# A change to a kernel

A Trainium2 kernel in raw Bass. Each change is traced through the code before it is run; then its result is given, and at the end why.

## The inputs

From the reference program:

~~~python
D_MODEL = 1024
BATCH = 1
SEQ = 256
DEPTH = 2
DA_HEADS = 4
DA_HEAD_DIM = 64
DA_QK_WIDTH = DA_HEADS * 2 * DA_HEAD_DIM
DA_WIDTH = DA_HEADS * 2 * DA_HEAD_DIM
MLA_HEADS = 8
MLA_Q_RANK = 256
MLA_KV_RANK = 128
MLA_NOPE = 64
MLA_ROPE = 32
MLA_V = 64
MLA_QK = MLA_NOPE + MLA_ROPE
MLA_WIDTH = MLA_HEADS * MLA_V
SSM_D_INNER = D_MODEL
SSM_HEAD_DIM = 64
SSM_HEADS = SSM_D_INNER // SSM_HEAD_DIM
SSM_GROUPS = 4
SSM_STATE = 128
SSM_CONV = 4
SSM_CHUNK = 128
SSM_CONV_DIM = SSM_D_INNER + 2 * SSM_GROUPS * SSM_STATE
FFN_DIM = 2816
FFN_CONV = 3
REL_BUCKETS = 32
REL_MAX_DIST = 128
ROPE_THETA = 10000.0
Q_BLOCK = 128
EPS = 1e-6
_IN_SIZES = (DA_QK_WIDTH, DA_QK_WIDTH, DA_WIDTH, MLA_Q_RANK, MLA_KV_RANK, MLA_ROPE,
             SSM_D_INNER, SSM_CONV_DIM, SSM_HEADS, 3 * D_MODEL)
IN_COLS = sum(_IN_SIZES)
_IN_OFFSETS = tuple(int(v) for v in np.cumsum(_IN_SIZES)[:-1])
f32 = jnp.float32
DEPTH_2 = 1
HEAD_DIM = 64
MIX_WIDTH = D_MODEL
A_WIDTH = A_HEADS * HEAD_DIM
def setup_inputs(seed=0):
    out = dict(first_inputs(seed))
    for name, value in second_inputs(seed + 1).items():
        if name != "x":
            out[name + "_2"] = value
    return out
def setup_inputs(seed=0):
    import zlib
    import numpy as np
    out = dict(_drawn_inputs(seed))
    spreads = {}
    factors = {'norm_mix': 3.187,
     'da_q_norm': 8.0,
     'da_k_norm': 5.042,
     'da_subln': 3.604,
     'mla_q_a_norm': 6.997,
     'mla_kv_a_norm': 5.219,
     'mla_q_norm': 5.474,
     'mla_k_norm': 8.0,
     'ssm_conv_b': 3.344,
     'ssm_norm': 2.969,
     'q_norm_g_2': 7.758,
     'k_norm_g_2': 4.533,
     'out_norm_a_g_2': 25.531,
     'out_norm_b_g_2': 25.237,
     'router_group_b_2': 33.344,
     'router_expert_b_2': 51.016,
     'final_norm_g_2': 7.548,
     'norm2_g_2': 8.0}
    for name, (base, spread) in spreads.items():
        noise = np.random.default_rng([zlib.crc32(name.encode()), seed]).standard_normal(out[name].shape)
        drawn = base * np.exp(spread * noise) if base else spread * noise
        out[name] = __import__('jax').numpy.asarray(drawn.astype(out[name].dtype))
    for name, factor in factors.items():
        out[name] = (out[name] * factor).astype(out[name].dtype)
    return out
~~~

## The kernel

This version passes the check below. Parts that the changes do not touch are left out, as marked.

~~~python
from contextlib import ExitStack
import numpy as np
import concourse.bass as bass
from concourse import mybir
F32 = mybir.dt.float32
I32 = mybir.dt.int32
ALU = mybir.AluOpType
ACT = mybir.ActivationFunctionType
AX = mybir.AxisListType.X
P = 128
D = 1024
SEQ = 256
T = SEQ // P
KT = D // P
# ... lines 15 to 21 left out
SM_H, SM_D, SM_G, SM_N = 16, 64, 4, 128
FFN = 2816
FT = FFN // P
BUCKETS, MAX_DIST = 32, 128
LAM_INIT = [0.8 - 0.6 * float(np.exp(-0.3 * l)) for l in range(DEPTH)]
C_Q, C_K, C_V, C_ML = 0, 512, 1024, 1536
ML_W = Q_RANK + KV_RANK + ML_R
# ... lines 29 to 53 left out
V_FW, V_FB, V_ADA, V_NM, V_NF, V_SN, V_QA, V_KVA, V_SUB = 0, 132, 176, 224, 232, 240, 248, 250, 251
# ... lines 55 to 61 left out
        for at, x in ((V_FW, v["ffn_conv_w"][l]), (V_FB, v["ffn_conv_b"][l]), (V_ADA, v["ada_b"][l]), (V_NM, v["norm_mix"][l]),
                      (V_NF, v["norm_ffn"][l]), (V_SN, v["ssm_norm"][l]), (V_QA, v["mla_q_a_norm"][l]), (V_KVA, v["mla_kv_a_norm"][l]),
                      (V_SUB, v["da_subln"][l]), (V_SW, v["ssm_conv_w"][l]), (V_SB, v["ssm_conv_b"][l]),
                      (V_DQ, np.tile(v["da_q_norm"][l], 2)), (V_DK, np.tile(v["da_k_norm"][l], 2))):
            x = columns(x)
            vectors[:, X_COLS + 384 * l + at:X_COLS + 384 * l + at + x.shape[1]] = x
    for at, name in ((W_N1, "norm1_g_2"), (W_OA, "out_norm_a_g_2"), (W_OB, "out_norm_b_g_2"), (W_N2, "norm2_g_2"), (W_FN, "final_norm_g_2")):
# ... lines 69 to 83 left out
def shape_constants():
# ... lines 85 to 93 left out
    half = BUCKETS // 2
# ... lines 95 to 131 left out
PAIR_CHUNKS = 3 * AT_ONCE
# ... lines 133 to 148 left out
class Use:
    def __init__(self, names, first=(0, 0), free=(1, 1)):
        self.buf, self.full, self.turn = {}, {}, {}
        full, turn = list(first), list(free)
# ... lines 153 to 173 left out
def program(nc, a, consts, put_rows, out):
    ctx = ExitStack()
    with ctx:
        def sb(name, shape, dt=F32):
            return ctx.enter_context(nc.sbuf_tensor(name, [P] + shape, dt))[:]
        def sem(name):
            return ctx.enter_context(nc.semaphore(name))
        def bc(ap, axis, n):
            ap = ap.unsqueeze(axis)
            shape = list(ap.shape)
            shape[axis] = n
            return ap.to_broadcast(shape)
        def shaped(ap, *shape):
            if len(shape) == 1:
                return ap
            names = "abcd"[:len(shape)]
            return ap.rearrange(f"p ({' '.join(names)}) -> p {' '.join(names)}", **dict(zip(names, shape)))
# ... lines 191 to 215 left out
        zb = sb("zb", [T, D])
        yT = sb("yT", [8, SEQ])
        ysT = sb("ysT", [8, SEQ])
# ... lines 219 to 245 left out
        E = view(8192, 8, P)
        stT = view(9216, D)
        xe = view(10240, SM_H, SM_D)
# ... lines 249 to 289 left out
        S2 = [zb[:, i, :] for i in range(2)]
        PT2 = [shaped(yT[:, 4 * i:4 * i + 4, :].rearrange("p h n -> p (h n)"), 8, P) for i in range(2)]
        late = ysT.rearrange("p h n -> p (h n)")
# ... lines 293 to 301 left out
        h2t = shaped(zb.rearrange("p t n -> p (t n)"), T, D)
        xg = shaped(yT.rearrange("p h n -> p (h n)"), 2, KT, P)
        ygs = late[:, 1024:2048]
        fin = zb
        sqx2 = shaped(zb.rearrange("p t n -> p (t n)"), KT, SEQ)
        sqx3 = yT
        r = lambda at, *shape: shaped(late[:, 512 + at:512 + at + int(np.prod(shape))], *shape)
# ... lines 309 to 314 left out
        h = lambda at, *shape: shaped(spare[:, at:at + int(np.prod(shape))], *shape)
# ... lines 316 to 325 left out
        ss = sb("ss", [64])
        rs = sb("rs", [64])
# ... lines 328 to 334 left out
        dt = sb("dt", [T, SM_H])
        dtn = sb("dtn", [T, SM_H])
        da = sb("da", [T, SM_H])
        csb = sb("csb", [T, SM_H])
        ecs = sb("ecs", [T, SM_H])
        acc = [ctx.enter_context(nc.psum_tensor(f"acc{b}", [P, 1024], F32))[:] for b in range(2)]
        aux = ctx.enter_context(nc.psum_tensor("aux", [P, 1024], F32))[:]
        aux2 = ctx.enter_context(nc.psum_tensor("aux2", [P, 512], F32))[:]
        pmod = ctx.enter_context(nc.psum_tensor("pmod", [P, 512], F32))[:]
        three_banks = [aux[:, 0:512], aux[:, 512:1024], aux2]
# ... lines 345 to 365 left out
        s_full, s_max, p_exp, w_mix = (sem(n) for n in ("s_full", "s_max", "p_exp", "w_mix"))
        t_full, t_out, o_full, o_out = (sem(n) for n in ("t_full", "t_out", "o_full", "o_out"))
        oa_rt, oa_n, yaT_t, yaT_out = (sem(n) for n in ("oa_rt", "oa_n", "yaT_t", "yaT_out"))
        m_sq, m_ss, m_rt, m_n, mT_t, mT_out = (sem(n) for n in ("m_sq", "m_ss", "m_rt", "m_n", "mT_t", "mT_out"))
        ybT_t, ybT_out = sem("ybT_t"), sem("ybT_out")
        z_tanh, tap0, c_tanh, xb_ready = (sem(n) for n in ("z_tanh", "tap0", "c_tanh", "xb_ready"))
        xsT_t, xs_out, cs_full, cs_out, ecs_out = (sem(n) for n in ("xsT_t", "xs_out", "cs_full", "cs_out", "ecs_out"))
        bm_t, bm_out, cb_full, cb_out = (sem(n) for n in ("bm_t", "bm_out", "cb_full", "cb_out"))
# ... lines 374 to 380 stand in the diff
        a2_ss, a2_rt = sem("a2_ss"), sem("a2_rt")
        s2_full, s2_max, p2_exp, t3_full, t3_out, o2_full, o2_out = (
            sem(n) for n in ("s2_full", "s2_max", "p2_exp", "t3_full", "t3_out", "o2_full", "o2_out"))
        on_ss, on_n, oT_t, oT_out = (sem(n) for n in ("on_ss", "on_n", "oT_t", "oT_out"))
        h2_t, h2_out, lg_full, lg_sub, lg_exp, top_sub, top_exp = (
            sem(n) for n in ("h2_t", "h2_out", "lg_full", "lg_sub", "lg_exp", "top_sub", "top_exp"))
        og_ready, pos_full, routed = sem("og_ready"), sem("pos_full"), sem("routed")
        pm_ready, gx_full, gx_out, pt_full, pt_out = (sem(n) for n in ("pm_ready", "gx_full", "gx_out", "pt_full", "pt_out"))
# ... lines 389 to 402 left out
        def layer_source(name, l):
            def rows_of(w, c0, c1, r0=0, r1=D):
                n = (r1 - r0) // P
                return w[l:l + 1, r0:r1, c0:c1].rearrange("l (k p) n -> p (l k) n", p=P), n * (c1 - c0), n
# ... lines 407 to 416 left out
            if name[:2] in ("ga", "gb", "gc"):
                c = C_G + D * "abc".index(name[1]) + 512 * int(name[2])
# ... lines 419 to 423 left out
            if name == "ba":
                return [rows_of(a["w_branch_a"], 0, D, 0, 512)]
            if name == "bb":
                return [rows_of(a["w_branch_b"], 0, D, 0, 512)]
# ... lines 428 to 430 left out
            if name[:2] == "dn":
                i = int(name[2:])
                return [rows_of(a["ffn_w_down"], 0, D, 512 * i, min(512 * i + 512, FFN))]
            raise ValueError(name)
        @block.sync
        def _(sp):
# ... lines 437 to 441 left out
            for i, (l, name) in enumerate(CHUNKS):
# ... lines 443 to 447 left out
                if name == "ml":
                    dst = shaped(ring[:, s, 0:8 * (ML_W + SM_H)], 8, ML_W + SM_H)
                    w = a["w_in"][l:l + 1].rearrange("l (k p) n -> p (l k) n", p=P)
                    sp.dma_start(dst[:, :, 0:ML_W], w[:, :, C_ML:C_ML + ML_W]).then_inc(landed[s], 16)
                    sp.dma_start(dst[:, :, ML_W:], w[:, :, C_DT:C_DT + SM_H]).then_inc(landed[s], 16)
# ... lines 453 to 458 left out
                else:
                    at = 0
                    for src, size, k in layer_source(name, l):
                        sp.dma_start(shaped(ring[:, s, at:at + size], k, size // k), src).then_inc(landed[s], 16)
                        at += size
# ... lines 464 to 478 left out
            for i, name in enumerate(MID_CHUNKS):
# ... lines 480 to 484 left out
                w, c0, c1 = {"m_qa": ("w_in_2", 0, 512), "m_kva": ("w_in_2", 512, 768), "m_qb": ("w_in_2", 768, 1280),
                             "m_kb": ("w_in_2", 1280, 1792), "m_vb": ("w_in_2", 1792, 2304),
                             "m_wo0": ("w_out_2", 0, 512), "m_wo1": ("w_out_2", 512, 1024)}[name]
                sp.dma_start(shaped(ring[:, s, 0:KT * (c1 - c0)], KT, c1 - c0),
                             a[w].rearrange("l (k p) n -> p (l k) n", p=P)[:, :, c0:c1]).then_inc(landed[s], 16)
# ... lines 490 to 516 left out
        def _(pe):
            def transposes(ins_outs, signal):
                for src, dst in ins_outs:
                    n = src.shape[0]
                    last = pe.transpose(dst, src, ident[0:n, 0:n])
                last.then_inc(signal, 1)
# ... lines 523 to 534 left out
            def ada_sum(i, signal, value):
                pe.wait_ge(signal, value)
                part = partial_of(i)
# ... lines 538 to 567 left out
            for l in range(DEPTH):
# ... lines 569 to 572 left out
                def open_acc(use):
                    b = LU.buf[use]
                    pe.wait_ge(acc_free[b], l * LU.per_turn[b] + LU.turn[use])
# ... lines 576 to 599 left out
                def gate_pieces(name, first, last, fresh=None):
                    w = shaped(arrived(name), KT, 512)
                    if first == 0:
                        open_acc(name)
                    for j in range(first, last):
                        feature_piece(name, j, w, P * j, hT, fresh=fresh if j == 0 else None)
# ... lines 606 to 668 left out
                for n, filler in enumerate(("ga0", "ga1", "gb0")):
                    da_scores(n)
                    gate_pieces(filler, 0, 3)
                    pe.wait_ge(w_mix, l * 3 + n + 1)
                    prob_transposes(4)
                    gate_pieces(filler, 3, 4)
                    values(n, da_unit(n), 2 * DA_D, lambda h, k: va[:, k, 2 * DA_D * h:2 * DA_D * (h + 1)])
                gate_pieces("gb1", 0, 4)
# ... lines 677 to 681 left out
                for i in range(8):
                    if i >= 3:
                        pe.wait_ge(mT_out, 8 * l + i - 2)
                    src, t, h0 = (qb, kb)[i // 4], i // 2 % 2, 4 * (i % 2)
                    transposes([(src[:, t, h0 + h, :], three_banks[i % 3][0:ML_QK, P * h:P * h + P]) for h in range(4)], mT_t)
                pe.wait_ge(mT_out, 8 * l + 8)
                v_of = lambda h, k: kv[:, k, P * h + ML_N:P * h + P]
                for n in range(3):
                    ml_scores(n)
                    w = shaped(arrived(f"z{n}"), KT, 512) if n < 2 else shaped(arrived("ba"), 4, D)
# ... lines 692 to 704 left out
                gate_pieces("xbc0", 0, 4)
# ... lines 706 to 708 left out
                gate_pieces("xbc1", 0, 4)
                gate_pieces("xbc2", 0, 4)
# ... lines 711 to 716 left out
                gate_pieces("xbc3", 0, 4)
# ... lines 718 to 721 left out
                transposes([(xb[:, 8 + g, 0:P], aux2[:, P * g:P * g + P]) for g in range(SM_G)], bm_t)
                w = shaped(arrived("bb"), 4, D)
# ... lines 724 to 727 left out
                def cb(t):
                    for g in range(SM_G):
                        mm = pe.matmul(aux2[:, P * g:P * g + P], xb[:, 8 + g, P * t:P * t + P],
                                       xb[:, 12 + g, P * t:P * t + P], start=True, stop=True)
                    mm.then_inc(cb_full, 1)
                def decays(hc):
                    pe.wait_ge(tria_ready, 4 * l + hc + 1)
# ... lines 735 to 738 left out
                def diagonal(hc):
                    t, h0 = hc // 2, 8 * (hc % 2)
                    pe.wait_ge(m_ready, 4 * l + hc + 1)
                    if hc == 0 or hc == 2:
                        pe.wait_ge(cb_out, 2 * l + t + 1)
                    else:
                        pe.wait_ge(y_out, 4 * l + hc)
                    for h in range(8):
                        mm = pe.matmul(aux2[:, SM_D * h:SM_D * h + SM_D], E[:, h, :],
                                       xdt[:, t, SM_D * (h0 + h):SM_D * (h0 + h + 1)], start=True, stop=True)
                    mm.then_inc(y_full, 1)
# ... lines 750 to 757 left out
                diagonal(0)
                decays(1)
                gate_pieces("gc0", 0, 2)
                diagonal(1)
                for g in range(SM_G):
                    mm = pe.matmul(aux[:, SEQ * g:SEQ * g + SEQ], bmt[:, P * g:P * g + P],
                                   xe[:, 4 * g:4 * g + 4, :].rearrange("p h d -> p (h d)"), start=True, stop=True)
# ... lines 765 to 790 stand in the diff
                    for j in range(4):
                        feature_piece(f"bc{i}", j, w, P * j, ysT)
                ada(10)
                pe.wait_ge(merged, l + 1)
                for i in range(2):
                    w = shaped(arrived(f"wo{i}"), KT, 512)
                    open_acc(f"wo{i}")
                    for j in range(4):
# ... lines 799 to 802 left out
                for i in range(11):
                    gate_pieces(f"up{i}", 0, 4, fresh=2 * KT * l + KT if i == 0 else None)
                open_acc("dn0")
                pe.wait_ge(act_ready, 11 * l + 10)
                for i in range(6):
                    k0, k1 = 4 * i, min(4 * i + 4, FT)
                    w = shaped(arrived(f"dn{i}")[:, 0:D * (k1 - k0)], k1 - k0, D)
                    if i == 5:
                        pe.wait_ge(act_ready, 11 * l + 11)
                    for k in range(k0, k1):
                        for f in range(KT):
                            dst = (acc[LU.buf["dn0"]], aux)[f // 4][:, SEQ * (f % 4):SEQ * (f % 4) + SEQ]
                            mm = pe.matmul(dst, w[:, k - k0, P * f:P * f + P], act[:, k, :],
# ... lines 816 to 827 left out
            def mid_token_chunk(name, width):
                w = shaped(mid_arrived(name)[:, 0:KT * width], KT, width)
                b = MU.buf[name]
                pe.wait_ge(acc_free[b], MU.turn[name])
# ... lines 832 to 853 left out
            for i, src in enumerate((qb2, kb2)):
                pe.wait_ge(t2_out, 2 + i)
                pe.wait_ge(b2_n, 1)
                transposes([(src[:, t, P * j:P * j + P], aux[:, SEQ * j + P * t:SEQ * j + P * t + P])
                            for j in range(4) for t in range(T)], t2)
            pe.wait_ge(t2_out, 4)
            for b in range(2):
                pe.wait_ge(acc_free[b], MU.turn[("m_vb", "m_kb")[b]] + 1)
# ... lines 862 to 944 left out
            def turn():
# ... lines 946 to 968 left out
            for q in range(PAIRS):
                b, c0 = q % 2, PAIR_CHUNKS * q
# ... lines 971 to 1022 left out
        def _(act_):
# ... lines 1024 to 1039 left out
            def root(dst, src, n, signal):
                act.activation(dst, src, ACT.Sqrt, bias=epsc[:, 0:1], scale=1.0 / n).then_inc(*signal)
# ... lines 1042 to 1048 left out
            for l in range(DEPTH):
                cc, rc = cols[:, l, :], rows[:, l, :]
# ... lines 1051 to 1054 left out
                def freed(use):
                    b = LU.buf[use]
                    act.wait_ge(acc_free[b], l * LU.per_turn[b] + LU.turn[use] + 1)
                def free(use):
                    return acc_free[LU.buf[use]], 1
                def gate(name, first, last):
                    n, c = {"a": 0, "b": 1, "c": 1}[name[1]], int(name[2])
                    for j in range(first, last):
                        src = full(name, j | 1)
                        i = act.activation(gates[:, n, 4 * c + j, :], src[:, SEQ * j:SEQ * j + SEQ], ACT.Tanh, scale=0.5)
                        if j == 3:
                            i.then_inc(*free(name))
# ... lines 1067 to 1084 left out
                act.activation(anega, rc[:, R_AL:R_AL + SM_H], ACT.Exp).then_inc(al_exp, 1)
# ... lines 1086 to 1091 left out
                for i, name in enumerate(("q", "k")):
                    for t in range(T):
                        src = full(name, t)[:, 512 * t:512 * t + 512]
                        copy(qk[:, i, t, :], src)
                        last = act.activation(sqqk[:, i, t, :], src, ACT.Square)
# ... lines 1097 to 1105 left out
                root(rs[:, 0:32], ss[:, 0:32], DA_D, (qk_rt, 1))
                for t in range(T):
                    src = full("ml", t)[:, 512 * t:512 * t + ML_W + SM_H]
                    copy(ml[:, t, :], src)
                    for i, (c0, c1) in enumerate(((0, Q_RANK), (Q_RANK, Q_RANK + KV_RANK), (Q_RANK + KV_RANK, ML_W))):
                        last = act.activation(junk[:, ML_W * t + c0:ML_W * t + c1], src[:, c0:c1], ACT.Square, accum_out=ssl[:, t, i:i + 1])
# ... lines 1112 to 1117 left out
                act.activation(rsl[:, :, 0], ssl[:, :, 0], ACT.Sqrt, bias=epsc[:, 0:1], scale=1.0 / Q_RANK)
                root(rsl[:, :, 1], ssl[:, :, 1], KV_RANK, (ml_rt, 1))
                for n in range(4):
                    act.wait_ge(qkT, 4 * l + n + 1)
                    dst = (qTa, kTa)[n // 2][:, 2 * (n % 2):2 * (n % 2) + 2, :].rearrange("p h n -> p (h n)")
                    i = act.activation(dst, three_banks[n % 3], ACT.Copy, scale=wqk) if n < 2 else copy(dst, three_banks[n % 3])
# ... lines 1124 to 1127 left out
                for j, c in enumerate((V_QA, V_QA + 1, V_KVA)):
                    last = act.activation(cT[:, j, :], aux[:, SEQ * j:SEQ * j + SEQ], ACT.Copy, scale=cc[:, c:c + 1])
# ... lines 1130 to 1140 left out
                act.activation(ecs, csb, ACT.Exp).then_inc(ecs_out, 1)
                act.wait_ge(m_ss, l + 1)
                root(rs[:, 0:32], ss[:, 0:32], ML_QK, (m_rt, 1))
                for n, filler in enumerate(("ga0", "ga1", "gb0")):
# ... lines 1145 to 1147 left out
                    gate(filler, 0, 2)
                    take_transposes(n, 4)
                    gate(filler, 2, 4)
                    act.wait_ge(o_full, l * 6 + n + 1)
                    for i in range(nh):
                        act.activation(junk[:, 512 * (n % 2) + P * i:512 * (n % 2) + P * (i + 1)], aux2[:, P * i:P * i + P], ACT.Square, accum_out=sso[:, t, h0 + i:h0 + i + 1])
                    copy(o[:, t, P * h0:P * (h0 + nh)], aux2[:, 0:P * nh]).then_inc(o_out, 1)
                act.drain()
                root(sso, sso, 2 * DA_D, (oa_rt, 1))
                gate("gb1", 0, 4)
                act.wait_ge(yaT_t, l + 1)
                act.activation(yT[:, 0:4, :].rearrange("p h n -> p (h n)"), aux, ACT.Copy, scale=subw).then_inc(yaT_out, 1)
# ... lines 1160 to 1163 left out
                for n in range(3):
                    t, h0, nh, nk = [(0, 0, 8, 1), (1, 0, 4, 2), (1, 4, 4, 2)][n]
                    exps(3 + n, [S[:, P * nk * i:P * nk * (i + 1)] for i in range(nh)])
                    for u in range(T):
                        if n < 2:
                            src = full(f"z{n}", u)[:, 512 * u:512 * u + 512]
                            act.activation(zb[:, u, 512 * n:512 * n + 512], src, ACT.Tanh, scale=0.5).then_inc(z_tanh, 1)
                        if u == 0:
                            take_transposes(3 + n, 8)
                def conv_silu(c):
                    for j in range(4):
                        f = 4 * c + j
                        act.activation(xb[:, f, :], full(f"xbc{c}", j | 1)[:, SEQ * j:SEQ * j + SEQ], ACT.Identity,
                                       scale=swh[:, 48 + f:49 + f], bias=swh[:, 64 + f:65 + f]).then_inc(tap0, 1)
# ... lines 1178 to 1184 left out
                copy(yT[:, 4:8, :].rearrange("p h n -> p (h n)"), aux).then_inc(ybT_out, 1)
                conv_silu(1)
                conv_silu(2)
                take_xs(0)
                conv_silu(3)
                take_xs(1)
                act.wait_ge(bm_t, l + 1)
                copy(bmt, aux2).then_inc(bm_out, 1)
# ... lines 1193 to 1211 stand in the diff
                act.wait_ge(merged_b, l + 1)
# ... lines 1213 to 1229 stand in the diff
                    for j in range(4):
                        f = (0, FT)[j // 2] + 2 * i + j % 2
                        act.activation(u4[:, i % 2, j, :], full(f"up{i}", j | 1)[:, SEQ * j:SEQ * j + SEQ], ACT.Identity,
                                       scale=cc[:, V_FW + 4 * FT + f:V_FW + 4 * FT + f + 1],
                                       bias=cc[:, V_FB + f:V_FB + f + 1]).then_inc(u_tap, 1)
                    freed(f"up{i}")
                    act.activation(sl[:, i % 2, :], u4[:, i % 2, 0:2, :].rearrange("p h n -> p (h n)"), ACT.Silu).then_inc(u_silu, 1)
                squares(4 * l + 4)
                act.wait_ge(x_ss, 2 * l + 3)
                root(rstd, aux2[:, 0:SEQ], D, (x_rt, 1))
            def square_x(n):
                squares(4 * DEPTH + 2 * (n - 1), (sqx, sqx2, sqx3)[n - 1])
            def root_x(n):
                act.wait_ge(x_ss, 2 * DEPTH + n)
                root(rstd, aux2[:, 0:SEQ], D, (x_rt, 1))
# ... lines 1245 to 1247 left out
            for t in range(T):
                src = mid_full("m_qa", t)[:, 512 * t:512 * t + 512]
                copy(qa2[:, t, :], src)
                last = act.activation(sqa2[:, t, :], src, ACT.Square)
            last.then_inc(acc_free[MU.buf["m_qa"]], 1)
            for t in range(T):
                src = mid_full("m_kva", t)[:, 512 * t:512 * t + 256]
                copy(ka2[:, t, :], src[:, 0:P])
                act.activation(sqk2[:, t, :], src[:, 0:P], ACT.Square)
                last = copy(va2[:, t, :], src[:, P:2 * P])
            last.then_inc(acc_free[MU.buf["m_kva"]], 1)
            act.wait_ge(a2_ss, 1)
            root(rs[:, 0:20], ss[:, 0:20], D2, (a2_rt, 1))
            for name, dst in (("m_qb", qb2), ("m_kb", kb2)):
                for t in range(T):
                    last = act.activation(dst[:, t, :], mid_full(name, t)[:, 512 * t:512 * t + 512], ACT.Copy,
                                          scale=D2 ** -0.5 if name == "m_qb" else 1.0)
# ... lines 1265 to 1274 left out
            for u in range(8):
# ... lines 1276 to 1284 left out
                if u == 3 or u == 7:
# ... lines 1286 to 1290 left out
                    root(ssq, ssq, 512, (on_ss, 1))
# ... lines 1292 to 1308 left out
            def turn_back(n):
                act.wait_ge(he_t, n)
                copy(heT, shaped(aux2, 4, P)).then_inc(he_out, 1)
# ... lines 1312 to 1344 left out
        def _(dve):
            D_ = dve.drain
            tt, ts, stt = dve.tensor_tensor, dve.tensor_scalar, dve.scalar_tensor_tensor
# ... lines 1348 to 1356 left out
            def angles():
# ... lines 1358 to 1373 left out
                half = 3.1415925
# ... lines 1375 to 1381 left out
                ts(turns, turns, half, -half, ALU.min, ALU.max).then_inc(rope_ang, 1)
# ... lines 1383 to 1390 left out
            def ada_partial(i, before, slot, landed_value):
# ... lines 1392 to 1394 left out
                w, part = shaped(ring[:, slot, :], KT, 512), partial_of(i)
# ... lines 1396 to 1420 left out
            for l in range(DEPTH):
                cc, rc = cols[:, l, :], rows[:, l, :]
# ... lines 1423 to 1426 left out
                def freed(use):
                    b = LU.buf[use]
                    dve.wait_ge(acc_free[b], l * LU.per_turn[b] + LU.turn[use] + 1)
# ... lines 1430 to 1435 left out
                def scale_x(scale):
                    for k in range(KT):
                        stt(hT[:, k, :], xT[:, k, :], scale[:, k:k + 1], rstd, ALU.mult, ALU.mult).then_inc(h_scaled, 1)
# ... lines 1439 to 1476 left out
                dve.tensor_reduce(ss[:, 0:32], sqqk.rearrange("p i t (g d) -> p (i t g) d", d=DA_D), AX, ALU.add).then_inc(qk_ss, 1)
# ... lines 1478 to 1481 left out
                tt(heads, heads, bc(rs[:, 0:32], 2, DA_D), ALU.mult).then_inc(qk_n, 1)
# ... lines 1483 to 1509 left out
                dve.tensor_copy(csb, shaped(pmod[:, 48:80], T, SM_H)).then_inc(cs_out, 1)
                qheads, kheads = qb.rearrange("p t h n -> p (t h) n"), kb.rearrange("p t h n -> p (t h) n")
                def latent_sums():
                    dve.wait_ge(m_sq, l + 1)
                    dve.tensor_reduce(ss[:, 0:16], sqq.rearrange("p t h n -> p (t h) n"), AX, ALU.add)
                    dve.tensor_reduce(ss[:, 16:32], sqk.rearrange("p t h n -> p (t h) n"), AX, ALU.add)
                    D_()
                    for t in range(T):
                        last = ts(ss[:, 16 + 8 * t:24 + 8 * t], ss[:, 16 + 8 * t:24 + 8 * t], ssl[:, t, 2:3], None, ALU.add)
                    last.then_inc(m_ss, 1)
                def latent_norms():
                    dve.wait_ge(m_rt, l + 1)
                    dve.reciprocal(rs[:, 0:32], rs[:, 0:32])
                    D_()
                    tt(qheads, qheads, bc(rs[:, 0:16], 2, ML_QK), ALU.mult)
                    for t in range(T):
                        tt(kb[:, t, :, 0:ML_N], shaped_kv(kv)[:, t, :, 0:ML_N], bc(rs[:, 16 + 8 * t:24 + 8 * t], 2, ML_N), ALU.mult)
                        tt(kb[:, t, :, ML_N:], bc(krr[:, t, :], 1, ML_H), bc(rs[:, 16 + 8 * t:24 + 8 * t], 2, ML_R), ALU.mult)
# ... lines 1528 to 1536 left out
                for n in range(3):
                    t, h0, nh, nk = [(0, 0, 4, 1), (1, 0, 2, 2), (1, 2, 2, 2)][n]
                    K = P * nk
                    k0 = P if t else 0
                    dve.wait_ge(s_full, l * 6 + n + 1)
                    maps = [shaped(S[:, 512 * m:512 * m + K * nh], nh, K) for m in range(2)]
                    for m in range(2):
                        tt(maps[m], shaped(aux[:, 512 * m:512 * m + K * nh], nh, K), biasm[:, h0:h0 + nh, k0:k0 + K], ALU.add)
# ... lines 1545 to 1549 left out
                    dve.reciprocal(rps[:, 0:2 * nh], psums[:, 0:2 * nh])
# ... lines 1551 to 1556 left out
                    for i in range(nh):
                        last = stt(maps[0][:, i, :], maps[0][:, i, :], rps[:, i:i + 1], maps[1][:, i, :], ALU.mult, ALU.add)
# ... lines 1559 to 1561 left out
                dve.reciprocal(sso, sso)
# ... lines 1563 to 1565 left out
                for n in range(3):
# ... lines 1567 to 1573 left out
                    if n < 2:
                        for u in range(T):
                            dve.wait_ge(z_tanh, 4 * l + 2 * n + u + 1)
                            part = zb[:, u, 512 * n:512 * n + 512]
                            last = stt(part, part, 1.0, acc[LU.buf[f"z{n}"]][:, 512 * u:512 * u + 512], ALU.add, ALU.mult)
                        last.then_inc(*free(f"z{n}"))
                    else:
                        for u in range(2):
                            part = gates[:, 0, 4 * u:4 * u + 4, :].rearrange("p k n -> p (k n)")
                            stt(part, part, 1.0, full(f"ba{u}", 3), ALU.add, ALU.mult).then_inc(*free(f"ba{u}"))
                    dve.wait_ge(p_exp, l * 6 + 3 + n + 1)
                    dve.reciprocal(rps[:, 0:nh], psums[:, 0:nh])
                    D_()
                    dve.wait_ge(o_full, l * 6 + 3 + n + 1)
                    tt(shaped(o[:, t, ML_V * h0:ML_V * (h0 + nh)], nh, ML_V), shaped(aux2[:, 0:ML_V * nh], nh, ML_V),
                       bc(rps[:, 0:nh], 2, ML_V), ALU.mult).then_inc(o_out, 1)
                for c in range(4):
                    dve.wait_ge(tap0, 16 * l + 4 * c + 4)
                    for k in (2, 1, 0):
                        d = 3 - k
                        for j in range(4):
                            f = 4 * c + j
                            last = stt(xb[:, f, d:], acc[LU.buf[f"xbc{c}"]][:, SEQ * j:SEQ * j + SEQ - d], swh[:, 16 * k + f:16 * k + f + 1],
# ... lines 1597 to 1601 left out
                    part = xb[:, 4 * c:4 * c + 4, :].rearrange("p h n -> p (h n)")
                    stt(part, th, 1.0, part, ALU.add, ALU.mult).then_inc(xb_ready, 1)
                    if c < 3:
                        ada(7 + c)
                def decay_rows(hc):
                    t, h0 = hc // 2, 8 * (hc % 2)
                    tt(tria, bc(tri, 1, 8), bc(da[:, t, h0:h0 + 8], 2, P), ALU.mult).then_inc(tria_ready, 1)
                def take_cb(t):
                    dve.wait_ge(cb_full, 2 * l + t + 1)
                    tt(cbm, shaped(aux2, SM_G, P), bc(tri, 1, SM_G), ALU.mult).then_inc(cb_out, 1)
# ... lines 1612 to 1625 stand in the diff
                    tt(shaped(xdt[:, t, :], SM_H, SM_D), shaped(xs[:, t, :], SM_H, SM_D), bc(dt[:, t, :], 2, SM_D), ALU.mult)
                branch_b(0)
                take_cb(0)
                for hc in range(4):
                    t, h0 = hc // 2, 8 * (hc % 2)
                    dve.wait_ge(r_full, 4 * l + hc + 1)
                    tt(E, shaped(aux, 8, P), bc(csb[:, t, h0:h0 + 8], 2, P), ALU.subtract)
                    D_()
                    ts(E, E, 0.0, None, ALU.min).then_inc(seg_ready, 1)
                    if hc < 3:
                        decay_rows(hc + 1)
                    half_y, half_x = y[:, t, SM_D * h0:SM_D * (h0 + 8)], xs[:, t, SM_D * h0:SM_D * (h0 + 8)]
                    tt(shaped(half_y, 8, SM_D), shaped(half_x, 8, SM_D), bc(rc[:, R_SD + h0:R_SD + h0 + 8], 2, SM_D), ALU.mult)
                    D_()
                    dve.wait_ge(seg_exp, 4 * l + hc + 1)
                    if t == 0:
                        tt(xe[:, h0:h0 + 8, :], shaped(xdt[:, t, SM_D * h0:SM_D * (h0 + 8)], 8, SM_D),
                           E[:, :, P - 1:P].to_broadcast([P, 8, SM_D]), ALU.mult)
                        D_()
                    groups = E.rearrange("p (g r) n -> p g r n", g=2)
                    tt(groups, groups, bc(cbm[:, h0 // 4:h0 // 4 + 2, :], 2, 4), ALU.mult).then_inc(m_ready, 1)
                    if hc == 0:
                        branch_b(1)
                        D_()
                        g0, g1 = (gates[:, n].rearrange("p k n -> p (k n)") for n in range(2))
# ... lines 1651 to 1672 stand in the diff
                ts(gmh, mod[:, 16:24], 0.5, None, ALU.mult)
                freed("gc0")
                freed("gc1")
                for i in range(2):
                    part, total = (gates[:, n, 4 * i:4 * i + 4, :].rearrange("p k n -> p (k n)") for n in (1, 0))
                    stt(part, part, 1.0, full(f"bc{i}", 3), ALU.add, ALU.mult).then_inc(*free(f"bc{i}"))
                    D_()
                    last = tt(total, total, part, ALU.add)
# ... lines 1681 to 1684 left out
                for i in range(2):
                    add_to_x(full(f"wo{i}", 3), 4 * i, gmh, f"wo{i}")
                    if i == 0:
                        dve.wait_ge(ada_done, 12 * l + 12)
                        tt(mod[:, 40:48], pmod[:, 40:48], cc[:, V_ADA + 40:V_ADA + 48], ALU.add)
                        D_()
                        stt(affn, mod[:, 32:40], 1.0, cc[:, V_NF:V_NF + KT], ALU.add, ALU.mult)
                invert_root(1)
                scale_x(affn)
                for i in range(11):
                    dve.wait_ge(u_tap, 44 * l + 4 * i + 4)
                    for k in (1, 0):
                        d = 2 - k
                        for j in range(4):
                            f = (0, FT)[j // 2] + 2 * i + j % 2
                            last = stt(u4[:, i % 2, j, d:], acc[LU.buf[f"up{i}"]][:, SEQ * j:SEQ * j + SEQ - d],
                                       cc[:, V_FW + 2 * FT * k + f:V_FW + 2 * FT * k + f + 1], u4[:, i % 2, j, d:], ALU.mult, ALU.add)
# ... lines 1702 to 1713 left out
            def norm_x(n, gain):
                dve.wait_ge(x_rt, 2 * DEPTH + n)
                dve.reciprocal(rstd, rstd)
                D_()
                for k in range(KT):
                    stt(hT[:, k, :], xT[:, k, :], gain[:, k:k + 1], rstd, ALU.mult, ALU.mult).then_inc(h_ready, 1)
# ... lines 1720 to 1722 left out
            for name in ("m_qa", "m_kva"):
                dve.wait_ge(acc_free[MU.buf[name]], MU.turn[name] + 1)
            dve.tensor_reduce(ss[:, 0:16], sqa2.rearrange("p t (h d) -> p (t h) d", d=D2), AX, ALU.add)
            dve.tensor_reduce(ss[:, 16:20], sqk2.rearrange("p t (h d) -> p (t h) d", d=D2), AX, ALU.add).then_inc(a2_ss, 1)
            dve.wait_ge(a2_rt, 1)
            dve.reciprocal(rs[:, 0:20], rs[:, 0:20])
            D_()
            qh, kh = qa2.rearrange("p t (h d) -> p (t h) d", d=D2), ka2.rearrange("p t (h d) -> p (t h) d", d=D2)
            tt(qh, qh, bc(rs[:, 0:16], 2, D2), ALU.mult)
            tt(kh, kh, bc(rs[:, 16:20], 2, D2), ALU.mult)
# ... lines 1733 to 1736 left out
            def rope2(x, heads, cos, sin):
                v = x.rearrange("p t (h s d) -> p t h s d", s=2, d=32)
                c, s = (bc(shaped(kc[:, at:at + 64], T, 32), 2, heads) for at in (cos, sin))
# ... lines 1740 to 1746 left out
            for name in ("m_qb", "m_kb"):
                dve.wait_ge(acc_free[MU.buf[name]], MU.turn[name] + 1)
# ... lines 1749 to 1751 left out
            def take_output(u):
# ... lines 1753 to 1756 left out
                tt(dst, shaped(aux2[:, 0:256], 2, 2, D2), bc(r, 3, D2), ALU.mult).then_inc(o2_out, 1)
            def norm_output(n):
                D_().then_inc(on_ss, 1)
                dve.wait_ge(on_ss, 2 * n + 2)
                dve.reciprocal(ssq, ssq)
# ... lines 1762 to 1769 left out
            for u in range(8):
                b, t = u % 2, u // 2 % 2
                dve.wait_ge(s2_full, u + 1)
                src = shaped(acc[b], 4, SEQ)
                if u >= 4:
# ... lines 1775 to 1777 left out
                    src = dst
                dve.tensor_reduce(nmx[:, 4 * b:4 * b + 4], src, AX, ALU.max, negate=True).then_inc(s2_max, 1)
# ... lines 1780 to 1791 left out
            for i in range(2):
                name = f"m_wo{i}"
                dve.wait_ge(acc_full[MU.buf[name]], MU.full[name] + 4)
                part = xT[:, 4 * i:4 * i + 4, :].rearrange("p k n -> p (k n)")
                tt(part, part, acc[MU.buf[name]], ALU.add).then_inc(x_new, 1)
# ... lines 1797 to 1894 left out
            def add_scattered(bank, n):
                dve.wait_ge(sc_full, n)
                for i in range(2):
                    part = xT[:, 4 * i:4 * i + 4, :].rearrange("p k n -> p (k n)")
# ... lines 1899 to 1950 left out
~~~

## The check

Each version is built for the chip and then run in the instruction-level simulator with its race detector on. The run must end, and the outputs must be finite and agree with the reference within bounds. A version can fail by a data race, a semaphore race, a deadlock, NaN or inf, wrong values, a read of memory that it has not written, or a refusal by the build. The simulator fills memory that was never written with NaN and refuses most reads of bytes that still belong to an earlier tile. The race detector takes semaphore waits and drains, with what follows from them, as order. Queue order serves between TensorE's matmuls and transposes, except in the row-tile case below; on another engine it does not order a compute instruction's write after an earlier compute instruction's read, whatever the distance. It also counts as data races, when nothing orders them, two engines on one PSUM bank and 32-partition quadrant, reads included; two matmuls from different row tiles of one tiling mode into one bank and quadrant; and two Pool instructions in which different Q7 cores both read or both write the same 16 partitions, the cores being counted from each operand's start partition. A wait on an engine's compute instruction covers its earlier compute instructions. Most reads of SBUF or PSUM bytes last written under another tensor's name are refused, padding included.

## Change 1, to the kernel above

~~~diff
--- before.py
+++ after.py
@@ -374,7 +374,7 @@
         tria_ready, r_full, seg_ready, seg_exp, m_ready, y_full, y_out = (
             sem(n) for n in ("tria_ready", "r_full", "seg_ready", "seg_exp", "m_ready", "y_full", "y_out"))
         st_full, st_out, yo_full, yo_out = (sem(n) for n in ("st_full", "st_out", "yo_full", "yo_out"))
-        y_gated, y_rt, y_n, ysT_t, ysT_out = (sem(n) for n in ("y_gated", "y_rt", "y_n", "ysT_t", "ysT_out"))
+        y_gated, y_rt, y_n, ysT_t, ysT_out, ysT_late = (sem(n) for n in ("y_gated", "y_rt", "y_n", "ysT_t", "ysT_out", "ysT_late"))
         merged_b, merged = sem("merged_b"), sem("merged")
         u_tap, u_silu, act_ready = (sem(n) for n in ("u_tap", "u_silu", "act_ready"))
         late_in, a2_n, b2_n, t2, t2_out = (sem(n) for n in ("late_in", "a2_n", "b2_n", "t2", "t2_out"))
@@ -765,26 +765,31 @@
                 mm.then_inc(st_full, 1)
                 pe.wait_ge(y_out, 4 * l + 2)
                 cb(1)
-                gate_pieces("gc0", 2, 4)
                 pe.wait_ge(st_out, l + 1)
                 decays(2)
-                gate_pieces("gc1", 0, 2)
+                gate_pieces("gc0", 2, 4)
                 diagonal(2)
                 decays(3)
-                gate_pieces("gc1", 2, 4)
-                diagonal(3)
+                gate_pieces("gc1", 0, 2)
+                pe.wait_ge(seg_ready, 4 * l + 4)
                 for g in range(SM_G):
                     mm = pe.matmul(aux[:, SEQ * g:SEQ * g + SEQ], xb[:, 12 + g, P:2 * P], stT[:, SEQ * g:SEQ * g + SEQ],
                                    start=True, stop=True)
                 mm.then_inc(yo_full, 1)
-                pe.wait_ge(y_n, 2 * l + 1)
-                pe.wait_ge(yo_out, l + 1)
+                diagonal(3)
+                gate_pieces("gc1", 2, 3)
+                pe.wait_ge(y_n, 3 * l + 1)
+                pe.wait_ge(yo_out, 2 * l + 2)
                 transposes([(y[:, 0, P * k:P * k + P], aux[:, P * k:P * k + P]) for k in range(KT)], ysT_t)
-                pe.wait_ge(y_n, 2 * l + 2)
-                pe.wait_ge(ysT_out, 3 * l + 1)
-                for k0 in (0, 4):
-                    transposes([(y[:, 1, P * k:P * k + P], aux[:, P * k:P * k + P]) for k in range(k0, k0 + 4)], ysT_t)
-                pe.wait_ge(ysT_out, 3 * l + 3)
+                pe.wait_ge(y_n, 3 * l + 2)
+                pe.wait_ge(y_out, 4 * l + 4)
+                transposes([(y[:, 1, P * k:P * k + P], aux2[:, P * k:P * k + P]) for k in range(4)], ysT_t)
+                gate_pieces("gc1", 3, 4)
+                pe.wait_ge(y_n, 3 * l + 3)
+                pe.wait_ge(ysT_out, 2 * l + 1)
+                transposes([(y[:, 1, P * k:P * k + P], aux[:, P * (k - 4):P * (k - 4) + P]) for k in range(4, 8)], ysT_t)
+                pe.wait_ge(ysT_out, 2 * l + 2)
+                pe.wait_ge(ysT_late, 2 * l + 2)
                 for i in range(2):
                     w = shaped(arrived(f"bc{i}"), KT, 512)
                     open_acc(f"bc{i}")
@@ -1193,19 +1198,21 @@
                 def seg_exps(hc):
                     act.wait_ge(seg_ready, 4 * l + hc + 1)
                     act.activation(E, E, ACT.Exp).then_inc(seg_exp, 1)
-                def squares_y(t):
-                    act.wait_ge(y_gated, 2 * l + t + 1)
-                    for g in range(SM_G):
+                def squares_y(part):
+                    t = part and 1
+                    act.wait_ge(y_gated, 3 * l + part + 1)
+                    for g in ((0, 1, 2, 3), (0, 1), (2, 3))[part]:
                         act.activation((th, sqy)[t][:, 256 * g:256 * g + 256], y[:, t, 256 * g:256 * g + 256], ACT.Square,
                                        accum_out=ss[:, SM_G * t + g:SM_G * t + g + 1])
                     act.drain()
-                def root_y(t):
-                    root(rs[:, SM_G * t:SM_G * t + SM_G], ss[:, SM_G * t:SM_G * t + SM_G], D // SM_G, (y_rt, 1))
-                def take_ysT(turn, k0, k1):
-                    t = turn // 2
+                def root_y(part):
+                    c0, c1 = ((0, 4), (4, 6), (6, 8))[part]
+                    root(rs[:, c0:c1], ss[:, c0:c1], D // SM_G, (y_rt, 1))
+                def take_ysT(turn):
                     act.wait_ge(ysT_t, 3 * l + turn)
-                    for k in range(k0, k1):
-                        last = act.activation(ysT[:, k, P * t:P * t + P], aux[:, P * k:P * k + P], ACT.Copy, scale=cc[:, V_SN + k:V_SN + k + 1])
+                    t = turn > 1
+                    for k in range(4):
+                        last = act.activation(ysT[:, k, P * t:P * t + P], (aux, aux2)[t][:, P * k:P * k + P], ACT.Copy, scale=cc[:, V_SN + k:V_SN + k + 1])
                     last.then_inc(ysT_out, 1)
                 seg_exps(0)
                 seg_exps(1)
@@ -1213,17 +1220,19 @@
                 gate("gc0", 0, 2)
                 act.wait_ge(st_full, l + 1)
                 copy(stT, aux).then_inc(st_out, 1)
+                seg_exps(2)
                 gate("gc0", 2, 4)
-                seg_exps(2)
-                gate("gc1", 0, 2)
                 squares_y(0)
                 seg_exps(3)
-                gate("gc1", 2, 4)
+                gate("gc1", 0, 2)
                 root_y(0)
-                take_ysT(1, 0, KT)
                 squares_y(1)
                 root_y(1)
-                take_ysT(3, 4, KT)
+                squares_y(2)
+                root_y(2)
+                take_ysT(1)
+                take_ysT(2)
+                gate("gc1", 2, 4)
                 norm_root()
                 norm_shift(1, mod[:, 24:32])
                 for i in range(11):
@@ -1612,14 +1621,25 @@
                 def branch_b(u):
                     part = gates[:, 1, 4 * u:4 * u + 4, :].rearrange("p k n -> p (k n)")
                     stt(part, part, 1.0, full(f"bb{u}", 3), ALU.add, ALU.mult).then_inc(*free(f"bb{u}"))
-                def gate_y(t):
-                    stt(y[:, t, :], y[:, t, :], 0.5, zb[:, t, :], ALU.mult, ALU.mult).then_inc(y_gated, 1)
-                def norm_y(t):
-                    dve.wait_ge(y_rt, 2 * l + t + 1)
-                    dve.reciprocal(rs[:, SM_G * t:SM_G * t + SM_G], rs[:, SM_G * t:SM_G * t + SM_G])
-                    D_()
-                    groups = y[:, t, :].rearrange("p (g n) -> p g n", g=SM_G)
-                    tt(groups, groups, bc(rs[:, SM_G * t:SM_G * t + SM_G], 2, D // SM_G), ALU.mult).then_inc(y_n, 1)
+                def gate_y(part):
+                    t, c0, c1 = ((0, 0, D), (1, 0, 512), (1, 512, D))[part]
+                    stt(y[:, t, c0:c1], y[:, t, c0:c1], 0.5, zb[:, t, c0:c1], ALU.mult, ALU.mult).then_inc(y_gated, 1)
+                def norm_y(part):
+                    t, g0, g1 = ((0, 0, 4), (1, 0, 2), (1, 2, 4))[part]
+                    dve.wait_ge(y_rt, 3 * l + part + 1)
+                    r_ = rs[:, SM_G * t + g0:SM_G * t + g1]
+                    dve.reciprocal(r_, r_)
+                    D_()
+                    groups = y[:, t, 256 * g0:256 * g1].rearrange("p (g n) -> p g n", g=g1 - g0)
+                    tt(groups, groups, bc(r_, 2, D // SM_G), ALU.mult).then_inc(y_n, 1)
+                def add_state(half):
+                    off, at = xe.rearrange("p h n -> p (h n)")[:, 512 * half:512 * half + 512], 512 * half
+                    tt(shaped(off, 8, SM_D), shaped(aux[:, at:at + 512], 8, SM_D), bc(ecs[:, 1, 8 * half:8 * half + 8], 2, SM_D),
+                       ALU.mult).then_inc(yo_out, 1)
+                    D_()
+                    tt(y[:, 1, at:at + 512], y[:, 1, at:at + 512], off, ALU.add)
+                    D_()
+                    gate_y(1 + half)
                 decay_rows(0)
                 dve.wait_ge(xs_out, 2 * l + 2)
                 for t in range(T):
@@ -1651,22 +1671,25 @@
                         tt(g0, g0, g1, ALU.add).then_inc(merged_b, 1)
                     if hc == 2:
                         gate_y(0)
+                    if hc == 3:
+                        dve.wait_ge(yo_full, l + 1)
+                        dve.wait_ge(ecs_out, l + 1)
+                        add_state(0)
                     dve.wait_ge(y_full, 4 * l + hc + 1)
                     tt(half_y, half_y, aux2, ALU.add).then_inc(y_out, 1)
                     if hc == 1:
                         take_cb(1)
+                D_()
+                add_state(1)
                 norm_y(0)
-                dve.wait_ge(yo_full, l + 1)
-                dve.wait_ge(ecs_out, l + 1)
-                off = E.rearrange("p h n -> p (h n)")
-                tt(shaped(off, SM_H, SM_D), shaped(aux, SM_H, SM_D), bc(ecs[:, 1, :], 2, SM_D), ALU.mult).then_inc(yo_out, 1)
-                D_()
-                tt(y[:, 1, :], y[:, 1, :], off, ALU.add)
-                D_()
-                gate_y(1)
                 norm_y(1)
-                dve.wait_ge(ysT_t, 3 * l + 2)
-                tt(ysT[:, 0:4, P:2 * P], shaped(aux[:, 0:512], 4, P), bc(cc[:, V_SN:V_SN + 4], 2, P), ALU.mult).then_inc(ysT_out, 1)
+                norm_y(2)
+                def scale_ysT(t, k0, src):
+                    tt(ysT[:, k0:k0 + 4, P * t:P * t + P], shaped(src, 4, P), bc(cc[:, V_SN + k0:V_SN + k0 + 4], 2, P), ALU.mult).then_inc(ysT_late, 1)
+                dve.wait_ge(ysT_t, 3 * l + 1)
+                scale_ysT(0, 4, aux[:, 512:1024])
+                dve.wait_ge(ysT_t, 3 * l + 3)
+                scale_ysT(1, 4, aux[:, 0:512])
                 dve.wait_ge(ada_done, 12 * l + ADA_AHEAD + 6)
                 tt(mod[:, 16:40], pmod[:, 16:40], cc[:, V_ADA + 16:V_ADA + 40], ALU.add)
                 D_()
~~~

### Trace

1. The hunks in order, facts only.
 - Semaphores: `ysT_late` is new.
 - PE: `decays(2)` now precedes the last two `gc0` pieces. The state product (`yo_full`, into `aux`) goes before `diagonal(3)`. `gc1` is split 0-2, 2-3, 3-4. The transposes of `y[:, 1]` go to `aux2` (k 0-3) and `aux[:, 0:512]` (k 4-7). Waits now use `3*l` on `y_n`, `2*l` on `yo_out` and `ysT_out`, and `2*l+2` on `ysT_late`.
 - ACT helpers: squares and roots come in three parts, and `take_ysT` copies four blocks.
 - ACT order: `seg_exps(2)` comes earlier, and `gate("gc1", 2, 4)` last.
 - DVE: `gate_y` and `norm_y` have three parts. `add_state` works per half in `xe` instead of `E`. `scale_ysT` runs twice.

2. Counts per layer. `y_gated`: `gate_y(0)` at hc 2, `gate_y(1)` in `add_state(0)`, `gate_y(2)` in `add_state(1)`; three. `y_rt` and `y_n`: three each. `yo_out`: two. `ysT_t`: three groups. `ysT_out`: two, both ACT. `ysT_late`: two, both DVE. For l=0 the waits are `y_n` 1, 2, 3, `yo_out` 2, `ysT_out` 1 then 2, `ysT_late` 2. For l=1 they are 4, 5, 6, then 4, then 3 and 4, then 4. They match, and each counter has one incrementing engine.

3. Could the new order deadlock? Take l=0. After `st_full`, PE needs `y_out` 2 for `cb(1)`; DVE gives it at hc 1 and then runs `take_cb(1)`. `decays(2)` needs `st_out`; ACT reaches that copy after `gate("gc0", 0, 2)`, whose pieces precede on PE. DVE at hc 2 gives `seg_ready` 3, and ACT's `seg_exps(2)` now stands directly after the copy. `m_ready` 3 releases `diagonal(2)`. `gate_y(0)` gives `y_gated` 1 before DVE waits for `y_full` 3, so `squares_y(0)` proceeds.

4. Continuing. PE `decays(3)` gives `r_full` 4, and then `gc1` pieces 0 and 1 go out. DVE hc 3 gives `seg_ready` 4, which releases both `seg_exps(3)` and PE's state product. DVE issues `m_ready` 4 before waiting for `yo_full` 1. PE's product needs only `st_out` and `seg_ready`, so no circle forms. `diagonal(3)` follows with `m_ready` 4 and `y_out` 3 available. DVE then meets `y_full` 4.

5. The tail. ACT: `gate("gc1", 0, 2)`, `root_y(0)`, `squares_y(1)` on `y_gated` 2, then `squares_y(2)` on `y_gated` 3. DVE issues both gatings before its first wait on `y_rt`. PE issues piece 2, transposes at `y_n` 1, transposes at `y_n` 2, issues piece 3, then needs `y_n` 3 and `ysT_out` 1. `norm_y(2)` needs `y_rt` 3, which precedes `take_ysT(1)` on ACT and needs nothing later from PE. DVE's waits on `ysT_t` 1 and 3 come after its norms. ACT's last gate needs piece 3, which is issued before PE's `y_n` 3 wait. DVE's `freed("gc1")` is later still. The chain ends.

6. Is `aux` overwritten early by the state product? `decays(3)` left its rows there. DVE reads them in `tt(E, shaped(aux, ...))`, drains, and then increments `seg_ready`. `pe.wait_ge(seg_ready, 4 * l + 4)` covers the read. The product spans both banks and DVE reads only after `yo_full`. Meanwhile `diagonal(3)` uses `aux2`, another bank. The next writer of `aux` waits for `yo_out` `2*l+2`, after both halves were read.

7. Banks of the y transposes. Group 1 fills both `aux` banks. ACT reads bank 0 (`aux[:, P*k]`, k 0-3) and DVE bank 1 (`aux[:, 512:1024]`). Group 3 writes bank 0 after `ysT_out` `2*l+1`, while DVE may still read bank 1; those are different banks. DVE's second `scale_ysT` reads bank 0 after `ysT_t` `3*l+3`. Group 2 writes `aux2` after `y_out` `4*l+4`, DVE's last read of `aux2`, and ACT reads it after `ysT_t` `3*l+2`. Both final waits stand before later PE work, so nothing overtakes a reader.

8. The accumulator banks for `gc1`: pieces 0 and 1 are in the first 512 columns, 2 and 3 in the second. `gate` takes `full(name, j | 1)`, so ACT touches bank 1 only after piece 3 and no PE write to that bank remains.

9. `xe` as scratch. PE read it in the state matmuls before `st_full`; `yo_full` is a later PE instruction, so DVE's wait covers that. DVE's own earlier writes of `xe` are followed by drains. `add_state(0)` writes 0:512, drains, adds, drains, gates; `add_state(1)` has 512:1024 to itself. `E` stays intact for `diagonal(3)`, which may be running then.

10. Same-engine order on `y`. `add_state(0)` touches `y[:, 1, 0:512]`, whose hc 2 addition is drained by the `D_()` calls of hc 3. The hc 3 addition goes to 512:1024 and is followed by `D_()` before `add_state(1)`. The undrained `gate_y(1)` is disjoint from it. `norm_y(0)` has a drain between reciprocal and product, which also drains `gate_y(2)` before `norm_y(2)` rewrites that half. Each norm's wait on `y_rt` follows ACT's drain after the squares, so the reads of `y` are over.

11. Slices and values. Part 1: ss 4:6, y columns 0:512, rs 4:6; part 2: ss 6:8, 512:1024, rs 6:8. `part and 1` gives 0, 1, 1. In `take_ysT`, `turn > 1` gives False or True; `P * t` is 0 or 128, and the tuple index works. `ysT` is filled: k 0-3 by ACT for both t, k 4-7 by DVE for both t, with `V_SN + k` as gain. Group 3's destination `P * (k - 4)` agrees with `aux[:, 0:512]`. The recurrent term is scaled by `ecs[:, 1, 8*half...]`, eight heads per half, and `ecs_out` is waited for. Both addends reach each half before it is gated: the half-0 diagonal came at hc 2, the half-1 one just before.

12. Does squaring early clobber something? `squares_y(1)` writes `sqy[0:512]` while `diagonal(3)` may read `E` and `xdt`. The definition of `sqy` is in lines left out. Were it on `stT`, `yo_full` before `y_gated` would cover it; on the `xe` half, the drain would. On `E` it would race. This stays open.

13. Operand legality: each new DVE `tt` has one PSUM input and writes SBUF fp32. The matmuls are moved, not new in form. One more semaphore counts toward the 256 that the Trainium skill's overview gives; the total is not visible.

14. Weighing. Every printed wait closes, the counts agree for both layers, and the arithmetic is equivalent. The riskiest visible access is the state product over `aux` ahead of `diagonal(3)`, closed by `pe.wait_ge(seg_ready, 4 * l + 4)`. The scratch of `add_state`, closed by `yo_full`, comes next. What remains is the unseen placement of `sqy`, which would show as a data race. The forecast is a pass.

Verdict before the run: it passes the check (chance of passing: 83 in 100).

### Result

The version passed the check. It also gave the right result on a Trainium2 chip.

## Why change 1 passed

A near version failed with a semaphore race:

~~~text
SemaphoreRace: PE (I-1557) waits for semaphore $199 ysT_out >= 2, which can be met by DVE (I-7861) (incremented it to 1), Activation (I-6408) (incremented it to 2) and also by Activation (I-6408) (incremented it to 2), Activation (I-6413) (incremented it to 3): on hardware the wait may pass after either.
~~~

From that version to this one:

~~~diff
--- before.py
+++ after.py
@@ -375,5 +375,5 @@
             sem(n) for n in ("tria_ready", "r_full", "seg_ready", "seg_exp", "m_ready", "y_full", "y_out"))
         st_full, st_out, yo_full, yo_out = (sem(n) for n in ("st_full", "st_out", "yo_full", "yo_out"))
-        y_gated, y_rt, y_n, ysT_t, ysT_out = (sem(n) for n in ("y_gated", "y_rt", "y_n", "ysT_t", "ysT_out"))
+        y_gated, y_rt, y_n, ysT_t, ysT_out, ysT_late = (sem(n) for n in ("y_gated", "y_rt", "y_n", "ysT_t", "ysT_out", "ysT_late"))
         merged_b, merged = sem("merged_b"), sem("merged")
         u_tap, u_silu, act_ready = (sem(n) for n in ("u_tap", "u_silu", "act_ready"))
@@ -787,7 +787,8 @@
                 gate_pieces("gc1", 3, 4)
                 pe.wait_ge(y_n, 3 * l + 3)
-                pe.wait_ge(ysT_out, 4 * l + 2)
+                pe.wait_ge(ysT_out, 2 * l + 1)
                 transposes([(y[:, 1, P * k:P * k + P], aux[:, P * (k - 4):P * (k - 4) + P]) for k in range(4, 8)], ysT_t)
-                pe.wait_ge(ysT_out, 4 * l + 4)
+                pe.wait_ge(ysT_out, 2 * l + 2)
+                pe.wait_ge(ysT_late, 2 * l + 2)
                 for i in range(2):
                     w = shaped(arrived(f"bc{i}"), KT, 512)
@@ -1685,5 +1686,5 @@
                 norm_y(2)
                 def scale_ysT(t, k0, src):
-                    tt(ysT[:, k0:k0 + 4, P * t:P * t + P], shaped(src, 4, P), bc(cc[:, V_SN + k0:V_SN + k0 + 4], 2, P), ALU.mult).then_inc(ysT_out, 1)
+                    tt(ysT[:, k0:k0 + 4, P * t:P * t + P], shaped(src, 4, P), bc(cc[:, V_SN + k0:V_SN + k0 + 4], 2, P), ALU.mult).then_inc(ysT_late, 1)
                 dve.wait_ge(ysT_t, 3 * l + 1)
                 scale_ysT(0, 4, aux[:, 512:1024])
~~~

The place where it could most easily have broken is the handover of `aux` between the y transposes. The first group fills both halves. ACT reads columns 0:512 and DVE reads 512:1024; then PE overwrites 0:512 with the third group. Here `ysT_out` is raised only by `take_ysT`, so `pe.wait_ge(ysT_out, 2 * l + 1)` can be met only by ACT's first copy. DVE's increments go to `ysT_late`, which PE awaits at `2 * l + 2` before the `bc` work.

In the near version both engines raised `ysT_out`, and PE waited for `4 * l + 2`. With l = 0 that is the message's `ysT_out >= 2`, reachable through DVE I-7861 together with ACT I-6408, or through ACT I-6408 and I-6413 (likely the two `take_ysT` calls). The rule for these waits, read from the message, is that an increment of 1 which the wait did not count must be ordered after the wait or after the increments that it counted.

On the printed order, DVE can add only one before the third group, since its second waits for `ysT_t` at `3 * l + 3`. Any count of 2 therefore includes ACT's first copy, and the overwritten half was free either way. That the near version would have given right data on a chip is likely; not run. The state product over `aux` is separately held by `pe.wait_ge(seg_ready, 4 * l + 4)`.

The trace in hindsight. The forecast was right. Step 2 decided it with "each counter has one incrementing engine", the property the near version lacked, and step 7 tied the waits to the two halves of `aux`. The recounted waits hold for both layers: `ysT_out` 1, 2, then 3, 4; `ysT_late` 2, then 4; `y_n` 1 to 3, then 4 to 6.

Step 13 is false in "each new DVE `tt` has one PSUM input": the add of `off` in `add_state` and the product in `norm_y` have none; only the `ecs` product and `scale_ysT` have one.

Step 12 rested on left-out lines for `sqy`; the pass settles that the simulator found no race there. The semaphore total of step 13 also fitted.

To carry over. When a change splits the copies out of one PSUM tile between two engines, check that every increment which an intermediate semaphore wait does not count is ordered after that wait or after the increments that it counts, and that the final wait covers both engines.
